# A change to a kernel

A Trainium2 kernel in raw Bass. Each change is traced through the code before it is run; then its result is given, and at the end why.

## The inputs

From the reference program:

~~~python
D_MODEL = 1024
BATCH = 1
SEQ = 256
DEPTH = 2
D_BRANCH = 512
M_HEADS = 4
M_HEAD_DIM = D_BRANCH // M_HEADS
M_CHUNK = 64
M_CONV = 4
R_BLOCKS = 8
R_BLOCK_DIM = D_BRANCH // R_BLOCKS
R_CONV = 4
R_C = 8.0
A_HEADS = 8
A_HEAD_DIM = D_BRANCH // A_HEADS
IDX_HEADS = 8
IDX_DIM = 64
TOPK_MAX = 256
Q_BLOCK = 128
ROPE_THETA = 10000.0
D_FF = 3 * D_MODEL
FFN_CONV = 3
EPS = 1e-6
IN_SPLITS = (
    2 * D_BRANCH,
    D_BRANCH,
    D_BRANCH,
    M_HEADS,
    M_HEADS,
    D_BRANCH,
    D_BRANCH,
    D_BRANCH,
    D_BRANCH,
    D_BRANCH,
    IDX_HEADS * IDX_DIM,
    IDX_DIM,
    IDX_HEADS,
    3 * D_MODEL,
)
N_IN = sum(IN_SPLITS)
DEPTH_2 = 1
D_MIX = 2 * D_MODEL
D_SSD = D_MIX // 2
D_SC = D_MIX - D_SSD
SSD_HEADDIM = 64
SSD_HEADS = D_SSD // SSD_HEADDIM
SSD_GROUPS = 4
SSD_HPG = SSD_HEADS // SSD_GROUPS
SSD_STATE = 128
SSD_CONV = 4
D_XBC = D_SSD + 2 * SSD_GROUPS * SSD_STATE
CHUNK = 128
SC_GROUPS = 16
SC_CONV = 3
N_META = 16
META_PAD = CHUNK - N_META
def setup_inputs(seed=0):
    out = dict(first_inputs(seed))
    for name, value in second_inputs(seed + 1).items():
        if name != "x":
            out[name + "_2"] = value
    return out
def setup_inputs(seed=0):
    import zlib
    import numpy as np
    out = dict(_drawn_inputs(seed))
    spreads = {}
    factors = {'mlstm_i_bias': 64.0,
     'rglru_b_a': 7.557,
     'rglru_b_x': 3.866,
     'ssd_norm_2': 10.044,
     'sc_norm_2': 11.072,
     'router_group_b_2': 24.818,
     'router_expert_b_2': 39.574,
     'norm_final_2': 8.067,
     'mlstm_conv_b': 2.917,
     'mlstm_norm': 2.784,
     'ssd_conv_b_2': 3.128,
     'norm_ffn_2': 7.451}
    for name, (base, spread) in spreads.items():
        noise = np.random.default_rng([zlib.crc32(name.encode()), seed]).standard_normal(out[name].shape)
        drawn = base * np.exp(spread * noise) if base else spread * noise
        out[name] = __import__('jax').numpy.asarray(drawn.astype(out[name].dtype))
    for name, factor in factors.items():
        out[name] = (out[name] * factor).astype(out[name].dtype)
    return out
~~~

## The kernel

This version passes the check below. Parts that the changes do not touch are left out, as marked.

~~~python
import math
from contextlib import ExitStack
import numpy as np
import concourse.bass as bass
from concourse import mybir
F32 = mybir.dt.float32
F32R = mybir.dt.float32r
I32 = mybir.dt.int32
ALU = mybir.AluOpType
ACT = mybir.ActivationFunctionType
AX_X = mybir.AxisListType.X
P = 128
T = 256
D = 1024
KT = D // P
DEPTH = 2
DB = 512
NB = DB // P
# ... lines 19 to 21 left out
HEADS_A = 8
# ... lines 23 to 27 left out
M_NORM, M_CW, M_CB, M_G, M_RW, M_RB, M_BA, M_BX, M_LAM, M_IB, M_FB, M_N = (
    0, 8, 40, 48, 52, 68, 72, 76, 80, 84, 85, 86)
F_CW, F_CB, F_NORM, F_N = 0, 72, 96, 104
# ... lines 31 to 84 left out
Q_NFIN, Q_NMIX, Q_CW, Q_CB, Q_D, Q_G, Q_SW, Q_SG, Q_NFF, Q_NOUT, Q_DT, Q_AL, Q_RB, Q_N = (
# ... lines 86 to 106 left out
COUNT = dict(
    hi_ready=PER_LAYER, lo_ready0=PER_LAYER // RING, lo_ready1=PER_LAYER // RING, lo_ready2=PER_LAYER // RING,
    group_done=G_LAYER, evac_act=EV_ACT, evac_dve=EV_DVE,
    landed0=16 * PER_LAYER // RING, landed1=16 * PER_LAYER // RING, landed2=16 * PER_LAYER // RING,
    par_w=64, small_landed=64, small_hi=1, small_lo=1, small_done=1,
    squares=8, squares_added=2, sum_done=2, std_ready=2, scaled=8, act_hi=4, act_lo=4, x_ready=8,
    u_hi=4, u_lo=4, ff_scaled=N_FF, ff_up=N_FF,
    conv_tap=6, silu_done=4,
    lam_abs=1, lam_exp=1, lam_ready=1, lru_gates=2, lru_i=1, lru_in=1, lru_a=1, lru_ratio=1, lru_root=1,
# ... lines 116 to 122 stand in the diff
)
def program(nc, xT, positions, par_1, consts, w_in, w_a, w_x, w_branch, w_out, ffn_up, ffn_down,
            par_2, mask_2, metaT, w_in_2, w_out_2, w_group, w_expert, e_gate, e_up, e_down, out):
    ctx = ExitStack()
    with ctx:
        first, second, mid, moe = ExitStack(), ExitStack(), ExitStack(), ExitStack()
        def sb(name, shape, dt=F32, scope=ctx):
            return scope.enter_context(nc.sbuf_tensor(name, shape, dt))
        psum = [ctx.enter_context(nc.psum_tensor(f"bank{i}", [P, 512], F32)) for i in range(8)]
        main = psum[0:2]
        sem = {n: ctx.enter_context(nc.semaphore(n)) for n in COUNT}
# ... lines 134 to 149 left out
        act_h = sb("act_h", [P, KT, T], F32R, first)
        act_l = sb("act_l", [P, KT, T], F32R, first)
# ... lines 152 to 154 left out
        pm = [par_all[:, l, 0:M_N] for l in range(DEPTH)]
        pf = [par_all[:, l, M_N:M_N + F_N] for l in range(DEPTH)]
        wa = sb("wa", [P, NB, P], scope=first)
        wx = sb("wx", [P, NB, P], scope=first)
        lam8 = sb("lam8", [P, 2, NB], scope=first)
        y_h = [sb(f"y_h{i}", [P, NB, T], F32R, first) for i in range(2)]
        y_l = [sb(f"y_l{i}", [P, NB, T], F32R, first) for i in range(2)]
        work = sb("work", [P, 62 * T], scope=first)
# ... lines 163 to 171 left out
        p2 = second.enter_context(nc.sbuf_tensor("p2", [P, Q_N], F32, side="right"))
        w_route = second.enter_context(nc.sbuf_tensor("w_route", [P, KT, 20], F32, side="right"))
        nff_m = second.enter_context(nc.sbuf_tensor("nff_m", [P, KT], F32, side="right"))
# ... lines 175 to 208 left out
        def at(kb, *shape):
            n = int(np.prod(shape))
            tile, kb = (work_b, kb - 57) if 57 <= kb < 73 else (work, kb - 16 if kb >= 73 else kb)
            o = int(kb * T)
            ap = tile[:, o:o + n]
            if len(shape) == 1:
                return ap
            names = "abcd"[:len(shape)]
            return ap.rearrange(f"p ({' '.join(names)}) -> p {' '.join(names)}",
                                **{a: s for a, s in zip(names[1:], shape[1:])})
        ident = cst[:, K_ID:K_ID + P]
        rot = cst[:, K_ROT:K_ROT + P]
        norm_f = at(0, KT, T)
        qi = at(0, NB, T)
        rope_in = [at(4, 2, T), at(6, 2, T)]
        prob = at(0, HEADS_A, T)
        q_c, k_c = at(8, NB, T), at(12, NB, T)
        v_c = at(16, 2, DB)
        ki = at(20, T)
        score, score_work = at(21, T), at(22, T)
        mask = [at(23.5, P), at(24, T)]
        rope_sin = [at(25, 2, T), at(27, 2, T)]
        relu = [at(37, 2, T), at(39, 2, T)]
        lru_x, lru_g, lru_r, lru_i, lru_t = (at(29 + 4 * i, NB, T) for i in range(5))
        prob_t = at(29, 2, HEADS_A, P)
        merged = at(37, KT, T)
        mqk = at(49, 2 * NB, T)
        mv = at(57, 2, DB)
        mo = at(61, NB, T)
        e_m, w_m = at(65, 384), at(66.5, 384)
        em_b, den_b, h_m, c_m, s_m, std_m = (at(68 + i, T) for i in range(6))
        gate = at(74, NB, T)
        small_raw = at(74, KT, P)
        small_h = y_h[1][:].rearrange("p b t -> p (b t)").rearrange("p (k m) -> p k m", k=KT)
        small_l = y_l[1][:].rearrange("p b t -> p (b t)").rearrange("p (k m) -> p k m", k=KT)
        u_sq, u_std, u_r = at(16, KT, T), at(24, T), at(25, T)
        ff_in = at(33, 2, T)
        sums_std, sums_r = at(65, T), at(66, T)
        f_row, t0, t1, t2, t3, g_row = (work[0:4, (50 + i) * T:(51 + i) * T] for i in range(6))
        rope_ki, f_in, ki_sin = at(49, T), at(50, T), at(51, T)
        iw = tiny[0:12, 0:T]
        m_row, em_r = tiny[0:4, T:2 * T], tiny[0:4, 2 * T:3 * T]
        lt = [tiny[:, 768 + 4 * i:772 + 4 * i] for i in range(5)]
        aw = tiny[:, 800:824].rearrange("p (s j) -> p s j", s=2)
        top8, a_max, a_sum, a_neg = (tiny[:, 824 + 8 * i:832 + 8 * i] for i in range(4))
        spare, spare_act = tiny[:, 856:857], tiny[:, 857:858]
        hid_f, ff_c, ff_g = at(0, 2, T), at(2, 2, T), at(4, 2, T)
        hid_h, hid_l = y_h[0], y_l[0]
        merge_t = [at(8, 2, T), at(10, 2, T)]
        y_attn = at(45, NB, T)
# ... lines 259 to 333 left out
        def need(eng, name, L, k):
            v = L * COUNT[name] + k
            if not isinstance(v, int) or v > 0:
                eng.wait_ge(sem[name], v)
        class Own:
# ... lines 339 to 343 left out
            def settle(self):
                self.eng.wait_ge(self.sem, self.base + self.k)
# ... lines 346 to 352 left out
        def lower_done(eng, L, c, n=0):
# ... lines 354 to 356 left out
        def slot_free(eng, L, c, n=0):
# ... lines 358 to 528 left out
        def _(pool):
# ... lines 530 to 559 left out
            nc.gpsimd.tensor_tensor(w_route[:], w_route[:], p2[:, Q_NFF:Q_NFF + KT].unsqueeze(2)
                                    .to_broadcast([P, KT, 20]), ALU.mult).then_inc(sem["moe_consts"], 1)
# ... lines 562 to 571 left out
        def _(act):
            own = Own(act, "own_act")
            A = nc.scalar.activation
            def split(L, c, n=0):
                need(act, landed(c), L, 16 * n + 16 * (c // RING + 1))
                slot_free(act, L, c, n)
                nc.scalar.copy(w_hi[c % RING][:], w_raw[c % RING][:]).then_inc(sem["hi_ready"], 1)
            def raw_upper(L, i):
                need(act, "x_ready", L, i + 1)
                for k in (2 * i, 2 * i + 1):
                    ins = A(u_h[:, k, :], x_t[:, k, :], ACT.Copy, scale=pf[L][:, F_NORM + k:F_NORM + k + 1])
                ins.then_inc(sem["u_hi"], 1)
            def raw_square(L, i):
                A(u_sq[:, 2 * i:2 * i + 2, :], x_t[:, 2 * i:2 * i + 2, :], ACT.Square).then_inc(sem["squares"], 1)
            def raw_deviation(L):
                own(A(spare_act, eps[:], ACT.Sqrt))
                need(act, "sum_done", L, 2)
                A(u_std, psum[7][:, 0:T], ACT.Sqrt, bias=eps[:], scale=1.0 / D).then_inc(sem["std_ready"], 1)
            def norm(L):
                own(A(spare_act, eps[:], ACT.Sqrt))
                for i in range(4):
                    need(act, "x_ready", L, 0)
                    A(norm_f[:, 2 * i:2 * i + 2, :], x_t[:, 2 * i:2 * i + 2, :], ACT.Square)\
                        .then_inc(sem["squares"], 1)
                need(act, "sum_done", L, 1)
                A(sums_std, psum[7][:, 0:T], ACT.Sqrt, bias=eps[:], scale=1.0 / D).then_inc(sem["std_ready"], 1)
                for i in range(4):
                    need(act, "scaled", L, 2 * i + 2)
                    nc.scalar.copy(act_h[:, 2 * i:2 * i + 2, :], norm_f[:, 2 * i:2 * i + 2, :])\
                        .then_inc(sem["act_hi"], 1)
            def evacuate(L, c):
# ... lines 603 to 608 left out
                if kind in ("rx", "mqk"):
                    dst, w, b, n = (lru_x, M_RW + 3 * 4, M_RB, 0) if kind == "rx" else (mqk, M_CW + 3 * 8, M_CB, 2)
                    for h in range(2):
                        j = 2 * i + h
                        ins = A(dst[:, j, :], ps[:, h, :], ACT.Identity, bias=pm[L][:, b + j:b + j + 1],
                                scale=pm[L][:, w + j:w + j + 1])
# ... lines 615 to 621 left out
                elif kind in ("qi", "q", "k"):
# ... lines 623 to 626 left out
                    ins = nc.scalar.copy(rope_in[n % 2], ps)
                elif kind == "v":
                    ins = nc.scalar.copy(v_c[:, :, i * 256:i * 256 + 256], ps)
                elif kind == "mv":
                    ins = nc.scalar.copy(mv[:, :, i * 256:i * 256 + 256], ps)
                elif kind == "mo":
                    ins = A(mo[:, 2 * i:2 * i + 2, :], ps, ACT.Sigmoid)
                elif kind == "gate":
# ... lines 635 to 638 left out
                    ins = A(gate[:, b:b + 2, :], ps, ACT.Tanh, scale=0.5)
                ins.then_inc(sem["evac_act"], 1)
            def silu(L, i):
                need(act, "evac_dve", L, 2 + i + 1)
                A(mqk[:, 2 * i:2 * i + 2, :], mqk[:, 2 * i:2 * i + 2, :], ACT.Silu).then_inc(sem["silu_done"], 1)
            def before(L):
# ... lines 645 to 647 left out
                nc.scalar.copy(small_h, small_raw).then_inc(sem["small_hi"], 1)
                need(act, "lam_abs", L, 1)
                A(lt[1], lt[0], ACT.Exp, scale=-1.0).then_inc(sem["lam_exp"], 1)
            def attention_exp(L, tile, heads):
                width = T if tile == 0 else P
                need(act, "max_ready", L, tile + 1)
                for h in heads:
                    pr = prob[:, h, 0:width]
                    ins = A(pr, pr, ACT.Exp, bias=a_neg[:, h:h + 1], accum_out=a_sum[:, h:h + 1])
                    if h < HEADS_A - 1:
# ... lines 658 to 663 stand in the diff
                s, half = (i // 2, i % 2) if i < 4 else (0, i % 2)
                nc.scalar.copy(prob_t[:, s, 4 * half:4 * half + 4, :],
                               ps[:].rearrange("p (h t) -> p h t", h=4)).then_inc(sem["turned"], 1)
            def mlstm(L, part, h):
                if part == ML_EXP:
                    need(act, "ml_sub", L, h + 1)
                    A(e_m, e_m, ACT.Exp, scale=-1.0).then_inc(sem["ml_exp"], 1)
                    if h >= 1:
                        need(act, "ml_h", L, h)
                    nc.scalar.copy(em_b, psum[6][:, 256:512]).then_inc(sem["ml_emb"], 1)
                if part == ML_SQUARE:
                    need(act, "ml_cent", L, h + 1)
                    A(s_m, c_m, ACT.Square).then_inc(sem["ml_sq"], 1)
                if part == ML_STD:
                    need(act, "ml_var", L, h + 1)
                    if h:
                        need(act, "y_lo", L, 1 + h)
                    A(std_m, psum[5][:, 256:512], ACT.Sqrt, bias=eps[:], scale=1.0 / P).then_inc(sem["ml_std"], 1)
                if part == ML_SPLIT:
                    y_upper(L, 2 + h, y_h[1][:, h, :], std_m)
            def y_upper(L, k, dst, src):
# ... lines 685 to 690 stand in the diff
                    turned(L, i + 1)
                for part, h in mlstm_parts(c, (ML_EXP, ML_SQUARE, ML_STD, ML_SPLIT)):
# ... lines 693 to 704 stand in the diff
                            bank = psum[(4, 2)[gate_i] + b // 2][:, 256 * (b % 2):256 * (b % 2) + 256]
                            ins = A(dst[:, b, :], bank, ACT.Sigmoid, bias=pm[L][:, bias + b:bias + b + 1])
                            if gate_i == 1 and b == NB - 1:
# ... lines 708 to 740 stand in the diff
                        if i >= 2:
# ... lines 742 to 749 stand in the diff
                if c in (MERGE - 1, MERGE):
                    for i in ((0, 1) if c < MERGE else (2, 3)):
                        need(act, "wb_sum", L, 4 + i + 1)
                        nc.scalar.mul(act_h[:, 2 * i:2 * i + 2, :], merged[:, 2 * i:2 * i + 2, :], 0.5)\
                            .then_inc(sem["merged_hi"], 1)
            def ffn_gate(L, n):
                need(act, "ff_scaled", L, n + 1)
                for h in range(2):
                    j = 2 * n + h
                    ins = A(ff_c[:, h, :], ff_in[:, h, :], ACT.Identity,
                            bias=pf[L][:, bass.ds(F_CB + j, 1)], scale=pf[L][:, bass.ds(F_CW + 48 + j, 1)])
# ... lines 761 to 767 left out
            def ffn_hidden(L, n):
# ... lines 769 to 771 left out
                nc.scalar.copy(hid_h[:, 0:2, :], hid_f).then_inc(sem["ff_hi"], 1)
# ... lines 773 to 814 left out
            def split_2(c):
                need(act, landed(c), DEPTH, 16 * (c // RING + 1))
                slot_free_2(act, c)
                nc.scalar.copy(w_hi[c % RING][:], w_raw[c % RING][:]).then_inc(sem["hi_ready"], 1)
            def deviation(n, out, width, bank=psum[7]):
                need(act, "sum_done", DEPTH, n + 1)
                A(out, bank[:, 0:width], ACT.Sqrt, bias=eps[:], scale=1.0 / D).then_inc(sem["std_ready"], 1)
            def upper_2(n, width):
                for i in range(4):
                    need(act, "scaled", DEPTH, 8 * n + 2 * i + 2)
                    nc.scalar.copy(act2_h[:, 2 * i:2 * i + 2, 0:width], norm_f2[:, 2 * i:2 * i + 2, 0:width])\
                        .then_inc(sem["act_hi"], 1)
            def evacuate_2(c):
                kind, i = SECTION_2[c]
                for half in range(2):
# ... lines 830 to 835 left out
                    if kind in ("x", "B", "C"):
                        dst, k = {"x": (xs, j), "B": (b_s, 8 + j), "C": (c_s, 12 + j)}[kind]
                        A(dst[:, j, :], ps[:, 0:TM], ACT.Identity, bias=p2[:, Q_CB + k:Q_CB + k + 1],
                          scale=p2[:, Q_CW + 48 + k:Q_CW + 49 + k]).then_inc(sem["tap_2"], 1)
                    elif kind == "z":
                        A(zs[:, j, :], ps[:, 0:T], ACT.Silu).then_inc(sem["ev_act_2"], 1)
                    else:
                        if j == 0:
                            act.wait_ge(sem["cb_ready"], 8)
                        nc.scalar.copy(ch[:, j, :], ps[:, 0:TM]).then_inc(sem["ev_act_2"], 1)
# ... lines 846 to 850 left out
            def ahead_2(c):
                if 11 <= c <= 18:
                    for h in (2 * (c - 11), 2 * (c - 11) + 1):
                        act.wait_ge(sem["decay_sub"], h + 1)
                        A(decay[h % 2], decay[h % 2], ACT.Exp).then_inc(sem["decay_exp"], 1)
                for g in at_step(SSD_STEPS, c, 2):
                    act.wait_ge(sem["ssd_norm"], g + 1)
                    nc.scalar.copy(y2_h[:, 2 * g:2 * g + 2, :], zs[:, 2 * g:2 * g + 2, :]).then_inc(sem["y2_hi"], 1)
                for g in at_step(SSD_STEPS, c, 0):
                    act.wait_ge(sem["ssd_gated"], g + 1)
                    A(gsq, gy, ACT.Square).then_inc(sem["ssd_sq"], 1)
# ... lines 862 to 869 left out
                for i in at_step(SC_STEPS, c, 1):
                    act.wait_ge(sem["sc_sum"], i + 1)
                    A(sc_s[i % 2], psum[4 + i % 2][:].rearrange("p (b t) -> p b t", b=2), ACT.Sqrt, bias=eps[:],
                      scale=1.0 / 64).then_inc(sem["sc_std"], 1)
                for i in at_step(SC_STEPS, c, 0):
                    act.wait_ge(sem["ev_dve_2"], evacuations_2(20 + i + 1, True))
                    A(sc_s[i % 2], v_sc[:, 2 * i:2 * i + 2, :], ACT.Square).then_inc(sem["sc_sq"], 1)
            def side_2(c):
                if c == 1:
# ... lines 879 to 881 left out
                    A(a_col[0:HEADS_S, :], p2[0:HEADS_S, Q_AL:Q_AL + 1], ACT.Exp).then_inc(sem["a_exp"], 1)
                    act.wait_ge(sem["dt_abs"], 1)
                    A(rows2[2], rows2[1], ACT.Exp, scale=-1.0).then_inc(sem["dt_exp"], 1)
                if c == 2:
# ... lines 886 to 888 left out
                    nc.scalar.copy(rows_h[:], decay_row[:, META:TM]).then_inc(sem["rows_hi"], 1)
# ... lines 890 to 905 left out
            def moe_upper(i):
                moe_land_done(act, i)
                moe_slot_free(act, i)
                nc.scalar.copy(hi_m[i % SPLITS], raw_m[i % RAWS]).then_inc(sem["hi_ready"], 1)
# ... lines 910 to 914 left out
            def moe_hidden(e):
                need(act, "turn_done", DEPTH, TURNED_MOE + e + 1)
                nc.scalar.copy(hidden[e][0], psum[2][:].rearrange("p (f t) -> p f t", f=4)).then_inc(sem["ff_hi"], 1)
            def moe_out(q):
                if q:
                    need(act, "bank_done", DEPTH, 4 * q)
                for b in range(2):
# ... lines 922 to 925 left out
                    nc.scalar.copy(o_h[:, b * 512:b * 512 + 512], psum[3 + b][:]).then_inc(sem["merged_hi"], 1)
# ... lines 927 to 954 left out
            A(token_std, psum[0][:, 40:42], ACT.Sqrt, bias=eps[:], scale=1.0 / D).then_inc(sem["route_act"], 1)
            act.wait_ge(sem["route_dve"], ROUTE_SCALE)
            for n, (half, s) in enumerate(((0, 0), (0, 1), (1, 0), (1, 1))):
                need(act, "turn_done", DEPTH, n + 1)
                A(ut_h[:, s, half * 512:half * 512 + 512], psum[4 + n][:], ACT.Copy, scale=token_r[:, s:s + 1])\
                    .then_inc(sem["turned"], 1)
            act.wait_ge(sem["route_dve"], ROUTE_MAX)
            A(route[0], route[0], ACT.Exp).then_inc(sem["route_act"], 1)
# ... lines 963 to 969 left out
            A(rcol[4], rcol[4], ACT.Exp).then_inc(sem["route_act"], 1)
            for k in range(KT):
                A(xt_h[:, k, 4 * P:SLOTS], psum[4 + k // 4][:, (k % 4) * P:(k % 4) * P + P], ACT.Copy,
                  scale=nff_m[:, k:k + 1]).then_inc(sem["act_hi"], 1)
            for i, (kind, e, half) in enumerate(MOE):
# ... lines 975 to 978 left out
                if (kind, e, half) == ("U", 0, 1):
                    for n in range(3):
# ... lines 981 to 983 left out
                        nc.scalar.copy(slots_t[:, q:q + w, :], psum[(5, 7, 5)[n]][:, 0:w * T]
                                       .rearrange("p (q t) -> p q t", q=w)).then_inc(sem["turned"], 1)
# ... lines 986 to 997 left out
        def _(dve):
# ... lines 999 to 1001 left out
            def step(ins):
                own(ins)
                own.settle()
# ... lines 1005 to 1083 left out
            def before(L):
# ... lines 1085 to 1087 left out
                V.tensor_tensor(small_l, small_raw, small_h.bitcast(F32), ALU.subtract).then_inc(sem["small_lo"], 1)
                lam = pm[L][:, M_LAM:M_LAM + NB]
# ... lines 1090 to 1094 left out
                own(V.tensor_scalar(lam8[:, 0, :], lt[0], 8.0, None, ALU.mult))
                own.settle()
                V.tensor_scalar(lam8[:, 1, :], lt[0], -8.0, None, ALU.mult).then_inc(sem["lam_ready"], 1)
            def rope(L, i):
                dst = (qi, q_c, k_c)[i // 2][:, 2 * (i % 2):2 * (i % 2) + 2, :]
                need(dve, f"rope_swap{i % 2}", L, 64 * (i // 2 + 1))
                own(V.tensor_tensor(rope_sin[i % 2], rope_sin[i % 2],
                                    sin_t[:].unsqueeze(1).to_broadcast([P, 2, T]), ALU.mult))
                own.settle()
                need(dve, "rope_cos", L, i + 1)
                V.tensor_tensor(dst, dst, rope_sin[i % 2], ALU.add).then_inc(sem["rope_done"], 1)
            def rope_key(L):
# ... lines 1107 to 1109 left out
                own(V.tensor_tensor(ki[up, :], rope_ki[up, :], cos_t[up, :], ALU.mult))
                own.settle()
                step(V.tensor_tensor(ki[up, :], ki[up, :], ki_sin[up, :], ALU.add))
                V.tensor_copy(ki[0:64, :], ki[up, :]).then_inc(sem["rope_done"], 1)
            def gate_rows(L, part):
                if part == 0:
                    need(dve, "rows_ready", L, 1)
                    step(V.tensor_copy(f_row, f_in[32:36, :]))
                    STT(t0, f_row, -1.0, f_row, ALU.mult, ALU.max).then_inc(sem["f_abs"], 1)
                    step(V.tensor_scalar(f_row, f_row, 0.0, None, ALU.min))
                if part == 1:
                    need(dve, "f_exp", L, 1)
                    log1p_half(t1, t0, t2, t3)
                if part == 2:
                    step(STT(t0, t2, -2.0, f_row, ALU.mult, ALU.add))
                    step(V.tensor_tensor_scan(g_row, ones[0:4, :], t0, 0.0, ALU.mult, ALU.add))
                    V.tensor_tensor(iw[0:4, :], iw[0:4, :], g_row, ALU.subtract).then_inc(sem["a_row"], 1)
                    need(dve, "a_row", L, 1)
                    step(V.tensor_tensor_scan(m_row, iw[0:4, :], iw[0:4, :], 0.0, ALU.max, ALU.max))
                    V.tensor_tensor(em_r, g_row, m_row, ALU.add).then_inc(sem["m_row"], 1)
                if part == 3:
                    need(dve, "aw_turned", L, 1)
                    ps = psum[5][:, 256:280].rearrange("p (s j) -> p s j", s=2)
                    own(V.tensor_copy(aw[:, :, 0:4], ps[:, :, 0:4]))
                    V.tensor_scalar(aw[:, :, 4:12], ps[:, :, 4:12], 8.0 ** -0.5 * 64.0 ** -0.5, None, ALU.mult)\
                        .then_inc(sem["aw_ready"], 1)
            def index_unit(L, u):
# ... lines 1137 to 1139 left out
                width = T if tile else P
                vis = cst[:, K_VIS:K_VIS + T] if tile else cst[:, K_VIS + P:K_VIS + T]
                for i in (2 * u, 2 * u + 1):
                    need(dve, "idx_relu", L, i + 1)
                    heads = 2 if tile else 4
                    r = relu[i % 2].rearrange("p b t -> p (b t)").rearrange("p (h s) -> p h s", h=heads)
                    for j in range(heads):
                        h = (4 * u if tile else 0) + i % 2 + 2 * j
                        first = h == 0
                        ins = STT(score[:, 0:width], r[:, j, :], aw[:, tile, 4 + h:5 + h],
                                  vis if first else score[:, 0:width], ALU.mult, ALU.add)
# ... lines 1151 to 1155 left out
            def select(L, tile, part):
                width = T if tile else P
                a, b = score[:, 0:width], score_work[:, 0:width]
# ... lines 1159 to 1168 left out
                STT(mask[tile][:, 0:width], b, BIG, vis, ALU.mult, ALU.add).then_inc(sem["mask_ready"], 1)
            def logits(L, u):
                tile = 1 if u < 2 else 0
                need(dve, "mask_ready", L, 1 if tile else 2)
                for i in range(2):
                    need(dve, "att_done", L, 2 * u + i + 1)
                    if u == 2 and i == 0:
                        need(dve, "turned", L, 4)
                    if tile:
                        ps = psum[(4 if u == 1 else 2) + i][:].rearrange("p (h s) -> p h s", h=2)
                        dst = prob[:, 4 * u + i:4 * u + 4:2, :]
                        m = mask[1].unsqueeze(1).to_broadcast([P, 2, T])
                    else:
                        ps = psum[2 + i][:].rearrange("p (h s) -> p h s", h=4)
                        dst = prob[:, i:HEADS_A:2, 0:P]
# ... lines 1184 to 1200 stand in the diff
                ins = V.tensor_copy(y_attn[:, :, tile * P:tile * P + P],
                                    psum[2][:].rearrange("p (b t) -> p b t", b=NB))
                ins.then_inc(sem["pv_out" if n == 0 else "yc_ready"], 1)
            def mlstm(L, part, h):
                if part == ML_ROWS:
                    need(dve, "ml_rows", L, h + 1)
                    mk = cst[:, K_CAUS:K_CAUS + T]
                    if h:
# ... lines 1209 to 1218 left out
                if part == ML_NUM:
# ... lines 1220 to 1223 left out
                    step(V.reciprocal(den_b, den_b))
# ... lines 1225 to 1231 left out
                    STT(c_m, psum[5][:, 0:256], -1.0 / P, h_m, ALU.mult, ALU.add).then_inc(sem["ml_cent"], 1)
                if part == ML_STD:
                    need(dve, "ml_std", L, h + 1)
                    step(V.reciprocal(s_m, std_m))
                    step(STT(c_m, c_m, pm[L][:, M_G + h:M_G + h + 1], s_m, ALU.mult, ALU.mult))
                    V.tensor_tensor(std_m, c_m, mo[:, h, :], ALU.mult).then_inc(sem["y_ready"], 1)
                if part == ML_SPLIT:
                    need(dve, "y_hi", L, 2 + h)
# ... lines 1240 to 1246 stand in the diff
                if c in (16, 22):
                    normalise(L, (c - 16) // 6)
                for part, h in mlstm_parts(c, (ML_EXP, ML_STD, ML_SPLIT)):
# ... lines 1250 to 1270 stand in the diff
                    step(V.tensor_tensor(lru_i, lru_i, lru_t, ALU.mult))
                    for b in range(NB):
                        own(V.tensor_tensor_scan(lru_x[:, b, :], lru_r[:, b, :], lru_i[:, b, :], 0.0,
                                                 ALU.mult, ALU.add))
                    own.settle()
                    V.tensor_tensor(lru_x, lru_x, lru_g, ALU.mult).then_inc(sem["y_ready"], 1)
                if c == 8:
                    rope(L, 3)
                    gate_rows(L, 3)
# ... lines 1280 to 1294 left out
                if c == 19:
                    pv_out(L, 0)
# ... lines 1297 to 1299 left out
                if c == 24:
                    pv_out(L, 1)
                for part, h in mlstm_parts(c, (ML_ROWS, ML_NUM, ML_MEAN)):
                    mlstm(L, part, h)
                if c == 26:
                    need(dve, "yc_hi", L, 1)
                    V.tensor_tensor(y_l[0][:], y_attn, y_h[0][:].bitcast(F32), ALU.subtract)\
                        .then_inc(sem["yc_lo"], 1)
                if c in (MERGE - 1, MERGE):
                    for i in ((0, 1) if c < MERGE else (2, 3)):
                        need(dve, "merged_hi", L, i + 1)
                        STT(act_l[:, 2 * i:2 * i + 2, :], merged[:, 2 * i:2 * i + 2, :], 0.5,
                            act_h[:, 2 * i:2 * i + 2, :].bitcast(F32), ALU.mult, ALU.subtract)\
                            .then_inc(sem["merged_lo"], 1)
            def of_tokens(count):
                return u_r.unsqueeze(1).to_broadcast([P, count, T])
            def ffn_conv(L, n):
# ... lines 1317 to 1320 left out
                for s in (1, 2):
# ... lines 1322 to 1329 left out
                    if s == 1:
                        own.settle()
# ... lines 1332 to 1618 left out
            def route_groups():
# ... lines 1620 to 1625 left out
                V.reciprocal(token_r, token_std).then_inc(sem["route_dve"], 1)
# ... lines 1627 to 1793 left out
        def _(pe):
            mm = nc.tensor.matmul
            def product(out, a_hi, a_lo, b_hi, b_lo, first, last):
                mm(out, a_hi, b_hi, start=first, stop=False, skip_group_check=True)
                mm(out, a_hi, b_lo, start=False, stop=False, skip_group_check=True)
                return mm(out, a_lo, b_hi, start=False, stop=last, skip_group_check=True)
# ... lines 1800 to 1809 left out
            def chunk(L, c):
# ... lines 1811 to 1833 left out
                for m in range(2):
                    for k in range(KT):
# ... lines 1836 to 1844 left out
                        else:
                            cs = slice(m * P, m * P + P)
                            ins = product(o, whi[:, k, cs], wlo[:, k, cs], act_h[:, k, :], act_l[:, k, :],
# ... lines 1848 to 1855 left out
            def mlstm(L, part, h):
                if part == ML_ROWS:
                    if h == 0:
                        need(pe, "em_row", L, 1)
# ... lines 1860 to 1864 left out
                    pick = ident[0:4, h:h + 1].to_broadcast([4, P])
                    mm(psum[6][:, 0:T], pick, m_row, start=True, stop=True)
                    mm(psum[6][:, T:2 * T], pick, em_r, start=True, stop=True)
# ... lines 1868 to 1889 left out
            def attention_scores(L, u):
                tile = 1 if u < 2 else 0
                for i in range(2):
                    heads = range(4 * u + i, 4 * u + 4, 2) if tile else range(i, HEADS_A, 2)
                    width = T if tile else P
# ... lines 1895 to 1897 left out
                    if u == 2:
                        need(pe, "turned", L, 4)
                        need(pe, "pv_out", L, 1)
                    for j, h in enumerate(heads):
                        r = slice(64 * (h % 2), 64 * (h % 2) + 64)
                        ins = mm(psum[(4 if u == 1 else 2) + i][:, j * width:j * width + width],
                                 q_c[r, h // 2, tile * P:tile * P + P], k_c[r, h // 2, 0:width],
                                 start=True, stop=True)
                    ins.then_inc(sem["att_done"], 1)
            def index_scores(L, u):
                tile = 1 if u < 2 else 0
                for i in range(2):
# ... lines 1910 to 1915 left out
                    width = T if tile else P
                    heads = range(4 * u + i, 4 * u + 4, 2) if tile else range(i, HEADS_A, 2)
                    for j, h in enumerate(heads):
                        r = slice(64 * (h % 2), 64 * (h % 2) + 64)
                        ins = mm(psum[2 + i][:, j * width:j * width + width],
                                 qi[r, h // 2, tile * P:tile * P + P], ki[r, 0:width], start=True, stop=True)
                    ins.then_inc(sem["idx_done"], 1)
            def turn_probs(L, i):
                s, half = (i // 2, i % 2) if i < 4 else (0, i % 2)
                need(pe, "prob_ready", L, 1 if i < 4 else 2)
                if i in (2, 3):
                    need(pe, "turned", L, i - 1)
                for j in range(4):
                    ins = nc.tensor.transpose(psum[2 + i % 2][:, j * P:j * P + P],
                                              prob[:, 4 * half + j, s * P:s * P + P], ident)
                ins.then_inc(sem["turn_done"], 1)
            def values(L, n):
                need(pe, "turned", L, 4 if n == 0 else 6)
                if n == 1:
                    need(pe, "pv_out", L, 1)
                spans = (0, 1) if n == 0 else (0,)
                for h in range(HEADS_A):
                    for s in spans:
                        r = 64 * (h % 2)
                        ins = mm(psum[2][r:r + 64, (h // 2) * P:(h // 2) * P + P],
                                 v_c[:, s, h * 64:h * 64 + 64], prob_t[:, s, h, :],
                                 start=s == spans[0], stop=s == spans[-1], skip_group_check=True)
# ... lines 1943 to 1948 stand in the diff
                        for b in range(NB):
# ... lines 1950 to 1960 stand in the diff
                    for s in range(2):
                        ins = nc.tensor.transpose(psum[5][:, 256 + 12 * s:268 + 12 * s], iw[:, s * P:s * P + P],
                                                  ident[0:12, 0:12])
                    ins.then_inc(sem["aw_turned"], 1)
                if c in (8, 9, 10):
                    index_scores(L, c - 8)
                if c in (12, 13):
# ... lines 1968 to 1980 left out
            def ffn_up_part(L, n, part):
# ... lines 1982 to 1992 left out
                for m, k in pairs_first if by_pair else rows_first:
# ... lines 1994 to 1996 left out
                    ins = product(main[part][:, m * T:m * T + T], whi[:, k, cs], wlo[:, k, cs],
                                  u_h[:, k, :], u_l[:, k, :], m == 0 and k == 0, k == KT - 1)
                ins.then_inc(sem["group_done"], 1)
            def ffn_down_part(L, n, first, last):
# ... lines 2001 to 2005 left out
                for m in range(KT):
                    for k in range(2):
                        cs = slice(m * P, m * P + P)
                        ins = product(psum[2 + m // 2][:, (m % 2) * T:(m % 2) * T + T], whi[:, k, cs], wlo[:, k, cs],
# ... lines 2010 to 2034 left out
            def sum_squares(n, width):
                need(pe, "squares_added", DEPTH, n + 1)
                mm(psum[7][:, 0:width], ones[:, 0:P], norm_f2[:, 0, 0:width], start=True, stop=True)\
# ... lines 2038 to 2150 left out
            def route_logits(i):
                pe.wait_ge(sem["x2_ready"], i + 1)
                for s in range(2):
# ... lines 2154 to 2157 left out
                    if i % 2:
                        ins.then_inc(sem["turn_done"], 1)
# ... lines 2160 to 2197 left out
            def slot_tables():
# ... lines 2199 to 2204 left out
                for n in range(3):
# ... lines 2206 to 2214 left out
                    ins.then_inc(sem["turn_done"], 1)
# ... lines 2216 to 2232 left out
            def moe_turn(e):
# ... lines 2234 to 2242 left out
                ins.then_inc(sem["turn_done"], 1)
# ... lines 2244 to 2387 left out
~~~

## The check

Each version is built for the chip and then run in the instruction-level simulator with its race detector on. The run must end, and the outputs must be finite and agree with the reference within bounds. A version can fail by a data race, a semaphore race, a deadlock, NaN or inf, wrong values, a read of memory that it has not written, or a refusal by the build. The simulator fills memory that was never written with NaN and refuses most reads of bytes that still belong to an earlier tile.

## Change 1, to the kernel above

~~~diff
--- before.py
+++ after.py
@@ -116,7 +116,7 @@
     y_ready=5, yc_ready=1, y_hi=5, y_lo=5, yc_hi=1, yc_lo=1,
     rows_ready=1, f_abs=1, f_exp=1, a_row=1, m_row=1, em_row=1, aw_turned=1, aw_ready=1,
     rope_cos=6, rope_swap0=192, rope_swap1=192, ki_swap=32, rope_done=7, idx_done=6, idx_relu=6, idx_used=6, mask_ready=2,
-    att_done=6, logits_ready=6, max_ready=2, prob_exp=2, prob_ready=2, turn_done=6, turned=6, pv_done=2, pv_out=1,
+    att_done=6, logits_ready=6, max_ready=2, prob_exp=2, prob_sum=2, prob_ready=2, turn_done=6, turned=6, pv_done=2, pv_out=1,
     ml_rows=4, ml_sub=4, ml_exp=4, ml_weight=4, ml_num=4, ml_h=4, ml_mean=4, ml_cent=4, ml_sq=4, ml_var=4,
     ml_std=4, ml_emb=4, wb_sum=8, merged_hi=4, merged_lo=4,
     ff_tap=N_FF, ff_conv=N_FF, ff_gelu=N_FF, ff_prod=N_FF, ff_hi=N_FF, ff_lo=N_FF, bank_done=3,
@@ -658,6 +658,14 @@
                         own(ins)
                     else:
                         ins.then_inc(sem["prob_exp"], 1)
+            def normalise(L, n):
+                need(act, "prob_sum", L, n + 1)
+                for h in range(HEADS_A):
+                    pr = prob[:, h, 0:(T, P)[n]]
+                    ins = A(pr, pr, ACT.Copy, scale=a_max[:, h:h + 1])
+                    if h < HEADS_A - 1:
+                        own(ins)
+                ins.then_inc(sem["prob_ready"], 1)
             def turned(L, i):
                 need(act, "turn_done", L, i + 1)
                 ps = psum[2 + i % 2]
@@ -685,6 +693,8 @@
                 need(act, "y_ready", L, k)
                 nc.scalar.copy(dst, src).then_inc(sem["y_hi"], 1)
             def ahead(L, c):
+                if c in (17, 23):
+                    normalise(L, (c - 17) // 6)
                 if c in (18, 19, 24):
                     i = {18: 0, 19: 2, 24: 4}[c]
                     turned(L, i)
@@ -693,12 +703,20 @@
                     mlstm(L, part, h)
             def side(L, c):
                 if c == 14:
+                    need(act, "m_row", L, 1)
+                    A(em_r, em_r, ACT.Exp, scale=-1.0).then_inc(sem["em_row"], 1)
                     attention_exp(L, 0, range(0, 4))
                 if c == 15:
                     attention_exp(L, 0, range(4, 8))
                 if c == 21:
                     attention_exp(L, 1, range(0, 8))
                 if c == 3:
+                    need(act, "small_done", L, 1)
+                    own(A(f_in[32:36, :], psum[6][32:36, 0:T], ACT.Identity, bias=pm[L][32:36, M_FB:M_FB + 1]))
+                    own(nc.scalar.copy(rope_ki[64:128, :], psum[6][64:128, 0:T]))
+                    own.settle()
+                    A(iw, psum[6][0:12, 0:T], ACT.Identity, bias=pm[L][0:12, M_IB:M_IB + 1])\
+                        .then_inc(sem["rows_ready"], 1)
                     for gate_i, dst, bias in ((0, lru_r, M_BA), (1, lru_i, M_BX)):
                         need(act, "lru_gates", L, gate_i + 1)
                         for b in range(NB):
@@ -708,33 +726,21 @@
                                 ins.then_inc(sem["lru_i"], 1)
                             else:
                                 own(ins)
-                    need(act, "small_done", L, 1)
-                    own(A(f_in[32:36, :], psum[6][32:36, 0:T], ACT.Identity, bias=pm[L][32:36, M_FB:M_FB + 1]))
-                    own(nc.scalar.copy(rope_ki[64:128, :], psum[6][64:128, 0:T]))
-                    own.settle()
-                    A(iw, psum[6][0:12, 0:T], ACT.Identity, bias=pm[L][0:12, M_IB:M_IB + 1])\
-                        .then_inc(sem["rows_ready"], 1)
+                    need(act, "f_abs", L, 1)
+                    A(t1, t0, ACT.Exp, scale=-1.0).then_inc(sem["f_exp"], 1)
                 if c == 4:
                     need(act, "lam_ready", L, 1)
                     for b in range(NB):
                         own(A(lru_t[:, b, :], lru_r[:, b, :], ACT.Tanh, scale=lam8[:, 1, b:b + 1]))
                     own.settle()
                     for b in range(NB):
-                        ins = A(lru_r[:, b, :], lru_r[:, b, :], ACT.Exp, scale=lam8[:, 0, b:b + 1])
-                        if b == NB - 1:
-                            ins.then_inc(sem["lru_a"], 1)
-                        else:
-                            own(ins)
-                    need(act, "f_abs", L, 1)
-                    A(t1, t0, ACT.Exp, scale=-1.0).then_inc(sem["f_exp"], 1)
+                        own(A(lru_r[:, b, :], lru_r[:, b, :], ACT.Exp, scale=lam8[:, 0, b:b + 1]))
+                    own.settle()
+                    need(act, "lru_in", L, 1)
+                    A(lru_x, lru_r, ACT.Square).then_inc(sem["lru_a"], 1)
                 if c == 5:
                     need(act, "lru_ratio", L, 1)
                     A(lru_t, lru_t, ACT.Sqrt).then_inc(sem["lru_root"], 1)
-                if c == 7:
-                    need(act, "m_row", L, 1)
-                    A(em_r, em_r, ACT.Exp, scale=-1.0).then_inc(sem["em_row"], 1)
-                if c == 8:
-                    y_upper(L, 1, y_h[0][:], lru_x)
                 if c in (8, 9, 10):
                     for i in (2 * (c - 8), 2 * (c - 8) + 1):
                         need(act, "idx_done", L, i + 1)
@@ -742,8 +748,11 @@
                             need(act, "idx_used", L, i - 1)
                         A(relu[i % 2], psum[2 + i % 2][:].rearrange("p (b t) -> p b t", b=2), ACT.Relu)\
                             .then_inc(sem["idx_relu"], 1)
-                if 13 <= c <= 16:
-                    silu(L, c - 13)
+                if c == 10:
+                    y_upper(L, 1, y_h[0][:], lru_x)
+                if c == 16:
+                    for i in range(4):
+                        silu(L, i)
                 if c == 26:
                     need(act, "yc_ready", L, 1)
                     nc.scalar.copy(y_h[0][:], y_attn).then_inc(sem["yc_hi"], 1)
@@ -1184,17 +1193,14 @@
                         m = mask[0].unsqueeze(1).to_broadcast([P, 4, P])
                     STT(dst, ps, 64.0 ** -0.5, m, ALU.mult, ALU.add).then_inc(sem["logits_ready"], 1)
             def row_max(L, n):
+                need(dve, "prob_ready", L, n)
                 width = T if n == 0 else P
                 need(dve, "logits_ready", L, 4 + 2 * n)
                 step(V.reduce_max(a_max, prob[:, :, 0:width], AX_X))
                 V.tensor_scalar(a_neg, a_max, -1.0, None, ALU.mult).then_inc(sem["max_ready"], 1)
             def normalise(L, n):
-                width = T if n == 0 else P
                 need(dve, "prob_exp", L, n + 1)
-                step(V.reciprocal(a_max, a_sum))
-                V.tensor_tensor(prob[:, :, 0:width], prob[:, :, 0:width],
-                                a_max.unsqueeze(2).to_broadcast([P, HEADS_A, width]), ALU.mult)\
-                    .then_inc(sem["prob_ready"], 1)
+                V.reciprocal(a_max, a_sum).then_inc(sem["prob_sum"], 1)
             def pv_out(L, n):
                 need(dve, "pv_done", L, n + 1)
                 tile = 1 - n
@@ -1240,7 +1246,7 @@
                     V.tensor_tensor(y_l[1][:, h, :], std_m, y_h[1][:, h, :].bitcast(F32), ALU.subtract)\
                         .then_inc(sem["y_lo"], 1)
             def ahead(L, c):
-                if c == 9:
+                if c == 12:
                     need(dve, "y_hi", L, 1)
                     V.tensor_tensor(y_l[0][:], lru_x, y_h[0][:].bitcast(F32), ALU.subtract)\
                         .then_inc(sem["y_lo"], 1)
@@ -1250,21 +1256,19 @@
                     mlstm(L, part, h)
             def side(L, c):
                 if c == 3:
+                    gate_rows(L, 0)
                     need(dve, "lru_i", L, 1)
                     V.tensor_tensor(lru_i, lru_i, lru_x, ALU.mult).then_inc(sem["lru_in"], 1)
+                    gate_rows(L, 1)
                 if c == 4:
-                    gate_rows(L, 0)
                     need(dve, "lru_a", L, 1)
-                    need(dve, "lru_in", L, 1)
-                    step(V.tensor_tensor(lru_x, lru_r, lru_r, ALU.mult))
                     STT(lru_t, lru_x, 1.0, lru_t, ALU.add, ALU.mult).then_inc(sem["lru_ratio"], 1)
+                    gate_rows(L, 2)
                 if c == 5:
                     rope(L, 0)
                     rope_key(L)
-                    gate_rows(L, 1)
                 if c == 6:
                     rope(L, 1)
-                    gate_rows(L, 2)
                 if c == 7:
                     rope(L, 2)
                     need(dve, "lru_root", L, 1)
@@ -1943,6 +1947,11 @@
                 ins.then_inc(sem["pv_done"], 1)
             def side(L, c):
                 if c == 3:
+                    need(pe, "small_lo", L, 1)
+                    for k in range(KT):
+                        ins = product(psum[6][:, 0:T], small_h[:, k, :], small_l[:, k, :], act_h[:, k, :],
+                                      act_l[:, k, :], k == 0, k == KT - 1)
+                    ins.then_inc(sem["small_done"], 1)
                     need(pe, "evac_dve", L, 2)
                     need(pe, "par_w", L, 64)
                     for w, bank in ((wa, 4), (wx, 2)):
@@ -1950,11 +1959,6 @@
                             ins = mm(psum[bank + b // 2][:, T * (b % 2):T * (b % 2) + T], w[:, b, :], lru_x[:, b, :],
                                      start=True, stop=True)
                         ins.then_inc(sem["lru_gates"], 1)
-                    need(pe, "small_lo", L, 1)
-                    for k in range(KT):
-                        ins = product(psum[6][:, 0:T], small_h[:, k, :], small_l[:, k, :], act_h[:, k, :],
-                                      act_l[:, k, :], k == 0, k == KT - 1)
-                    ins.then_inc(sem["small_done"], 1)
                 if c == 8:
                     need(pe, "a_row", L, 1)
                     need(pe, "lru_i", L, 1)
~~~

### Trace

1. Hunks in order.
- COUNT gains `prob_sum=2`.
- ACT gains `normalise`: eight Copy activations over `prob`, scaled by `a_max`, called in `ahead` at 17 and 23.
- The ACT `em_r` Exp moves from c 7 to c 14.
- At c 3 the small-product evacuation (`f_in`, `rope_ki`, `iw`) moves before the gate sigmoids, and the `t1` Exp moves in from c 4.
- At c 4 ACT takes over the square into `lru_x`.
- `y_upper(L, 1, ...)` moves from c 8 to c 10, after the relus.
- The silus gather at c 16.
- DVE: `row_max` gains a wait, `normalise` shrinks to a reciprocal, the `y_l[0]` subtraction moves from c 9 to c 12, and the `gate_rows` parts 0 to 2 move to c 3 and 4.
- PE: the small product (`psum[6]`) goes before the gate matmuls (banks 4, 5, 2, 3).

2. Does `prob_sum` count correctly? Two calls per layer (DVE c 16 and 22) give two increments. ACT waits for `2L+1` and `2L+2`. Semaphores are made from COUNT, so the name exists. `prob_ready` still gets two increments per layer, now from ACT. Closed.

3. Is the normalised tile right? For n 0, `(T, P)[0]` is 256 and for n 1 it is 128, as before. `a_max[:, h:h+1]` is a [P,1] scale. The Trainium skill's ScalarE page permits a per-partition pointer scale. The eight heads 0 to 7 write separate rows; 0 to 6 increment own, 7 increments `prob_ready`. The skill's PSUM page gives ScalarE a strict FIFO queue, and `attention_exp` signals its last head in the same form. The values remain exp times reciprocal sum.

4. Can DVE overwrite `a_max` while ACT reads it? `row_max(L, 1)` writes it through `reduce_max`. The added `need(dve, "prob_ready", L, n)` waits for `2L+1`, so tile 0's scaling has finished. `row_max(L, 0)` waits for `2L`: zero is skipped in layer 0, and 2 in layer 1 covers the previous layer. The reciprocal reads `a_sum` after `prob_exp`, and the next Exp round follows `max_ready`, later on DVE. Both buffers are ordered.

5. Is there a cycle between the two `normalise` functions? ACT exps finish in side 15; DVE waits `prob_exp` at 16; ACT waits `prob_sum` at 17. The second round is 21, 22, 23. PE `turn_probs` waits `prob_ready`, and ACT `turned` begins at 18, after 17. For tile 1, 23 precedes 24. No cycle appears.

6. Walk c 3. PE waits `small_lo` and makes `small_done`, then needs `evac_dve` 2 and `par_w`, then makes the gates. ACT waits `small_done`, makes `rows_ready`, waits gates 1 and 2, makes `lru_i`, then waits `f_abs`. DVE waits `rows_ready`, makes `f_abs`, waits `lru_i`, makes `lru_in`, then `gate_rows(L, 1)` waits `f_exp`. Every wait has a producer placed earlier on its queue, so this section proceeds. `psum[6]` differs from gate banks 2 to 5.

7. Walk c 4. ACT writes tanh to `lru_t` and exp to `lru_r`, settles, waits `lru_in` and squares `lru_r` into `lru_x`. The old readers of `lru_x` are PE's gates, finished before `lru_i`, and DVE's product, finished at `lru_in`. DVE then waits `lru_a` for its `STT`, which covers the tanh too. ACT's Sqrt waits `lru_ratio`. Same arithmetic, with buffers ordered.

8. Gate rows: `gate_rows(L, 2)` follows part 1 on DVE and signals `a_row`, then `m_row`. PE waits `a_row` at c 8 for `iw`. ACT's `em_r` wait for `m_row` moved to 14. Does `mqk`, `at(49, 8 blocks)`, now overwrite `g_row` (block 55) unordered? ACT's relu for i 2 at c 9 needs `idx_used` 1, made by DVE index work that consumes `aw`, after `m_row` on DVE's in-order queue. The placement of the `mqk` chunks is left out, but silu 0 formerly ran at 13, consistent with evacuation after c 9. PE's ML_ROWS waits `em_row`.

9. Moved `y_upper`: it needs `y_ready` 1, produced by DVE at c 7. It formerly stood before the relu loop. `relu` is blocks 37 to 40, and `lru_r` is `29+4*2` = 37 to 40. DVE scans read `lru_r` at c 7. Does ACT's first relu overwrite it early? For i 0 and 1 no `idx_used` wait applies; the only printed wait is `idx_done`. From i 2 on, `idx_used` places the write after DVE's later index work. PE's `index_scores` follows `a_row` and `lru_i`, both before the scans, so those waits alone do not protect the two slots.

10. The remaining chain for step 9 is PE's weight handshake. PE chunk 8 needs its low part, whose semaphore DVE increments. If DVE lowers chunk 8 after its side 7, `lo_ready` follows the scans and their settle, and PE's index scores inherit that order through chunk 8. The DVE loop order and lines 1910 to 1915 are left out. This place is neither proven broken nor closed by a printed wait.

11. `y_l[0]` subtraction: ACT side 10 writes `y_h[0]` after `y_ready`; DVE ahead 12 waits `y_hi` 1. `lru_x` (29 to 32) stays untouched until `prob_t`, written from c 18. The first branch consumer waits for `y_lo` in lines left out; a cycle would require that consumer in or before chunk 11.

12. Silus: four at c 16 need `evac_dve` 3 to 6. The last formerly ran at 16 too, so its input is due by then. In-place Silu on `mqk` is unchanged, and its consumers count `silu_done`. No value changes.

13. Weighing: new semaphore, scaling, and LRU chain close. The riskiest access is ACT's first relu over `lru_r`, a possible data race, not closed by a printed line. No certain failure is established, so a pass is forecast with a race as the main alternative.

Verdict before the run: it passes the check (chance of passing: 60 in 100).

### Result

The version failed with a data race.

~~~text
RaceCondition: Single-core race (core 0)
READ(work) without proper synchronization with prior op WRITE(work) which is Activation instruction #31, but this READ is only synchronized with Activation instructions through #30.
Prior Instruction I-898 : ACT Activation wait:S[lru_gates]>=1 out=[dt.float32@work_set+9472:[[15872, 128], [1, 256]]] in=[dt.float32@bank4_set:[[512, 128], [1, 256]], dt.float32@par_all_set+72:[[380, 128], [1, 1]], 1, 0] func=ActivationFunctionType.Sigmoid  update:S[own_act]++1
Current Instruction I-915 : ACT Activation wait:S[lam_ready]>=1 out=[dt.float32@work_set+11520:[[15872, 128], [1, 256]]] in=[dt.float32@work_set+9472:[[15872, 128], [1, 256]], 0, dt.float32@lam8_set+4:[[8, 128], [1, 1]], 0] func=ActivationFunctionType.Tanh  update:S[own_act]++1
~~~

## Trying a fix

The first printed operation is the Sigmoid of gate 0, block 0: it writes `lru_r` at `work` + 9472 = 37 * 256 and increments `own_act`. The second is the `c == 4` Tanh, which reads those bytes and waits only for `lam_ready`. Before the change, the small product's `own.settle()` stood after the sigmoids. Moving that group before them left no settle between Sigmoid and Tanh. ACT's later `f_abs` wait likely vouches for the `iw` activation, #30, but not for #31. The repair needs a settle before the first Tanh, which keeps the new order of `c == 3`. A second moved ordering is mended too: `y_upper` used to wait for `y_ready` before the first relu, whose blocks 37 to 40 are the `lru_r` that DVE's scans read.

~~~diff
--- before.py
+++ after.py
@@ -730,4 +730,5 @@
                     A(t1, t0, ACT.Exp, scale=-1.0).then_inc(sem["f_exp"], 1)
                 if c == 4:
+                    own.settle()
                     need(act, "lam_ready", L, 1)
                     for b in range(NB):
@@ -743,4 +744,5 @@
                     A(lru_t, lru_t, ACT.Sqrt).then_inc(sem["lru_root"], 1)
                 if c in (8, 9, 10):
+                    need(act, "y_ready", L, 1)
                     for i in (2 * (c - 8), 2 * (c - 8) + 1):
                         need(act, "idx_done", L, i + 1)
~~~

The settle waits for every counted sigmoid, so all four Tanh reads of `lru_r` are ordered. The `y_ready` wait stands where `y_upper` waited before and its producer is DVE's `c == 7`, so no cycle is expected. No semaphore total changes. The remaining risk is a fault the first race hid: the moved `em_r` Exp, the gathered silus or the later `y_l[0]` subtraction against consumers in left-out lines. Chance of passing: 72 in 100.

The patched version passed the check.

The patched version was not run on a chip. `own.settle()` cures the reported race and keeps the moved block in place. The `y_ready` wait is not proven necessary by this run. It restores the order that the passing kernel had, and its repeats at c 9 and 10 add nothing. The first relu writes blocks 37 and 38 only; the second writes 39 and 40. That `f_abs` vouches for #30 stays a guess, as `Own` and parts of the queues are left out.

## Why change 1 failed

The rule comes from the message: this ACT read needs a wait or an explicit drain that covers the earlier ACT write. In the passing kernel the `own.settle()` in the small product's evacuation supplied it, and the sigmoids stood before that line. The settle after the Tanh comes too late.

Harm on a chip is unclear. The Trainium skill's VectorE page reports stale same-engine reads, a ScalarE accumulator case included, but says that one intervening DVE op removes them. Here at least five ACT operations, four `lru_i` sigmoids and the `t1` Exp, separate the last `lru_r` write from the Tanh.

The trace in hindsight. Step 7 went wrong. It began "ACT writes tanh to `lru_t`" and ended "buffers ordered", checking `lru_x` and `lru_t` but never who orders the Tanh's input `lru_r` after its own engine's sigmoids. Step 6 walked c 3 for deadlock and PSUM bank overlap only and missed what the moved block carried. The minus and plus copies of `own.settle()`, with `own(ins)` in the sigmoid loop, showed the loss. Step 13 repeated the error when it counted the LRU chain as closed.

Step 3 leaned on a strict FIFO queue, which alone does not state completion; the form itself passed.

Steps 9 and 10 named a second hazard, the first relus over blocks 37 to 40, and step 10 then leaned on an assumed DVE order. The patched version puts a printed `y_ready` wait there. Whether the overlap would fail by itself was not run.

To carry over. When a block holding `own.settle()` is moved past instructions that signal only through `own(...)`, list each later read or overwrite of their outputs, and each later overwrite of their inputs, on that engine and find the wait, direct or through another engine, or the explicit drain, that now covers it. Do the same for a moved call whose wait guarded a reused buffer.
